# A change to a kernel

A Trainium2 kernel in raw Bass. Each change is traced through the code before it is run; then its result is given, and at the end why.

## The inputs

From the reference program:

~~~python
D_MODEL = 1024
BATCH = 1
SEQ = 2048
DEPTH = 1
N_MIXERS = 3
NORM_EPS = 1e-6
RW_HEAD = 64
RW_HEADS = D_MODEL // RW_HEAD
RW_WIDTH = RW_HEADS * RW_HEAD
RW_DECAY_RANK = 64
RW_AAA_RANK = 64
RW_VRES_RANK = 32
RW_GN_EPS = 64e-5
SSD_EXPAND = 2
SSD_WIDTH = SSD_EXPAND * D_MODEL
SSD_HEAD = 64
SSD_HEADS = SSD_WIDTH // SSD_HEAD
SSD_GROUPS = 8
SSD_STATE = 128
SSD_CONV = 4
SSD_CHUNK = 128
SSD_CONV_DIM = SSD_WIDTH + 2 * SSD_GROUPS * SSD_STATE
SB_HEAD = 64
SB_HEADS = D_MODEL // SB_HEAD
SB_WIDTH = SB_HEADS * SB_HEAD
SB_BLOCK = 128
SB_SCALE = 1.0 / math.sqrt(SB_HEAD)
MIX_WIDTH = D_MODEL
CONV_WIDTH = MIX_WIDTH // 2
ATTN_HEADS = 8
HEAD_DIM = (MIX_WIDTH - CONV_WIDTH) // ATTN_HEADS
ATTN_WIDTH = ATTN_HEADS * HEAD_DIM
CONV_K = 3
DILATED_CONFIGS = ((128, 1), (512, 4), (2048, 16))
Q_BLOCK = 128
NUM_BUCKETS = 32
MAX_DISTANCE = 1024
EPS = 1e-6
NEG = -1e30
_drawn_inputs = setup_inputs
def setup_inputs(seed=0):
    out = dict(first_inputs(seed))
    for name, value in second_inputs(seed + 1).items():
        if name != "x":
            out[name + "_2"] = value
    return out
def setup_inputs(seed=0):
    import zlib
    import numpy as np
    out = dict(_drawn_inputs(seed))
    spreads = {}
    factors = {'l0_w_up': 4.522,
     'l0_gn_b': 8.0,
     'conv_b_2': 8.0,
     'q_norm_w_2': 8.0,
     'k_norm_w_2': 8.0,
     'rel_bias_2': 3.568}
    for name, (base, spread) in spreads.items():
        noise = np.random.default_rng([zlib.crc32(name.encode()), seed]).standard_normal(out[name].shape)
        drawn = base * np.exp(spread * noise) if base else spread * noise
        out[name] = __import__('jax').numpy.asarray(drawn.astype(out[name].dtype))
    for name, factor in factors.items():
        out[name] = (out[name] * factor).astype(out[name].dtype)
    return out
~~~

## The kernel

This version passes the check below. Parts that the changes do not touch are left out, as marked.

~~~python
import math
from contextlib import ExitStack
import numpy as np
import concourse.bass as bass
from concourse import mybir
F32 = mybir.dt.float32
F16 = mybir.dt.float16
ALU = mybir.AluOpType
ACT = mybir.ActivationFunctionType
AX = mybir.AxisListType
ds = bass.ds
T = 2048
D = 1024
KT = D // 128
HALF = T // 2
HB = HALF // 512
RANK = 64
EPS = 1e-6
VEC_NAMES = ["norm1", "mu_r", "mu_k", "mu_v", "mu_g", "mu_w", "mu_a", "w0", "a0", "k_k", "k_a", "r_k",
             "gn_w", "gn_b", "norm2"]
V = {n: KT * i for i, n in enumerate(VEC_NAMES)}
NVEC = KT * len(VEC_NAMES)
# ... lines 23 to 29 left out
HEADS = 8
DH = 64
OROW = HEADS * (DH + 2)
VROW = HEADS * (DH + 1)
class Semaphores:
    def __init__(self, nc, scope):
        self.nc, self.made = nc, []
        scope.callback(self.clear)
    def new(self, name):
        self.made.append(self.nc.alloc_semaphore(name))
        return self.made[-1]
    def clear(self):
        self.nc.clear_and_free_semaphores(self.made)
        self.nc.all_engine_barrier()
def firm_wait(eng, sem, value, passed):
    eng.wait_ge(sem, value)
    eng.sem_inc(passed, 1)
class Place:
    def __init__(self, eng, sems, per, t, ahead=1, lag=0):
        self.eng, self.sems, self.per, self.t, self.ahead, self.sent = eng, sems, per, t, ahead, {}
# ... lines 50 to 66 left out
    def did(self, ins, name, by=1):
# ... lines 68 to 74 left out
def product_parts(w_hi, w_lo, x_hi, x_lo):
    return ((w_hi, x_hi), (w_hi, x_lo), (w_lo, x_hi))
def norm_phase(nc, name, src, h, gain, rel_bias, onehot, lines, skew, s_skew):
    NB = T // 512
    with ExitStack() as c:
        sems = Semaphores(nc, c)
        sq = [c.enter_context(nc.sbuf_tensor(f"{name}_sq{i}", [128, 512], F32)) for i in range(4)]
        ones = c.enter_context(nc.sbuf_tensor(f"{name}_ones", [128, 128], F32))
        s_ones = sems.new(f"{name}_ones")
        var = c.enter_context(nc.sbuf_tensor(f"{name}_var", [128, T], F32))
        rstd = c.enter_context(nc.sbuf_tensor(f"{name}_rstd", [128, T], F32))
        total = [c.enter_context(nc.psum_tensor(f"{name}_total{i}", [128, 512], F32)) for i in range(NB)]
        loaded = [sems.new(f"{name}_loaded{k}") for k in range(KT)]
        squared = sems.new(f"{name}_squared")
        summed = sems.new(f"{name}_summed")
        meaned = sems.new(f"{name}_meaned")
        rooted = sems.new(f"{name}_rooted")
        inverted = sems.new(f"{name}_inverted")
        rb = c.enter_context(nc.sbuf_tensor(f"{name}_rb", [BUCKETS + 1, HEADS], F32))
        hot = c.enter_context(nc.sbuf_tensor(f"{name}_hot", [BUCKETS + 1, len(DILATIONS), SKEW], F32))
        flat = c.enter_context(nc.sbuf_tensor(f"{name}_flat", [HEADS, len(DILATIONS), SKEW], F32))
        line_ps = [c.enter_context(nc.psum_tensor(f"{name}_line{g}", [128, 512], F32)) for g in range(len(DILATIONS))]
        s_neg, s_bias, s_line, s_flat, s_lines = (sems.new(f"{name}_{n}") for n in ("neg", "bias", "line", "flat",
                                                                                    "lines"))
        block = c.enter_context(nc.Block())
        @block.gpsimd
        def _(pool):
            pool.memset(ones[:], 1.0).then_inc(s_ones, 1)
            pool.memset(rb[:], NEG).then_inc(s_neg, 1)
            pool.wait_ge(s_neg, 1)
            pool.dma_start(rb[0:BUCKETS, :], rel_bias).then_inc(s_bias, 16)
            pool.dma_start(hot[:], onehot).then_inc(s_bias, 16)
            pool.wait_ge(s_flat, len(DILATIONS))
            pool.dma_start(lines.rearrange("(g n) x -> n g x", n=HEADS), flat[:]).then_inc(s_lines, 16)
            pool.wait_ge(s_lines, 16)
            for g in range(len(DILATIONS)):
                heads = slice(g * HEADS, (g + 1) * HEADS)
                pool.dma_start(skew[heads].rearrange("n (p x) -> n p x", x=SKEW),
                               lines[heads].unsqueeze(1).to_broadcast([HEADS, 128, SKEW])).then_inc(s_skew, 16)
        @block.sync
        def _(sp):
            for k in range(KT):
                if src is not None:
                    sp.dma_start(h[:, k, :], src[:, k, :]).then_inc(loaded[k], 16)
        @block.scalar
        def _(act):
            for b in range(NB):
                for k in range(KT):
                    n = b * KT + k
                    if src is not None:
                        act.wait_ge(loaded[k], 16)
                    if n >= 4:
                        act.wait_ge(summed, n - 3)
                    act.activation(sq[n % 4][:], h[:, k, 512 * b:512 * b + 512], ACT.Square).then_inc(squared, 1)
            for b in range(NB):
                act.wait_ge(meaned, b + 1)
                act.activation(rstd[:, 512 * b:512 * b + 512], var[:, 512 * b:512 * b + 512],
                               ACT.Sqrt).then_inc(rooted, 1)
        @block.tensor
        def _(pe):
            pe.wait_ge(s_ones, 1)
            pe.wait_ge(s_bias, 32)
            for g in range(len(DILATIONS)):
                pe.matmul(line_ps[g][0:HEADS, 0:SKEW], rb[:], hot[:, g, :], start=True, stop=True).then_inc(s_line, 1)
            for b in range(NB):
                for k in range(KT):
                    pe.wait_ge(squared, b * KT + k + 1)
                    pe.matmul(total[b][:], ones[:], sq[(b * KT + k) % 4][:],
                              start=k == 0, stop=k == KT - 1).then_inc(summed, 1)
        @block.vector
        def _(dve):
            for g in range(len(DILATIONS)):
                dve.wait_ge(s_line, g + 1)
                dve.tensor_copy(flat[:, g, :], line_ps[g][0:HEADS, 0:SKEW]).then_inc(s_flat, 1)
            for b in range(NB):
                dve.wait_ge(summed, KT * (b + 1))
                dve.tensor_scalar(var[:, 512 * b:512 * b + 512], total[b][:], 1.0 / D, EPS,
                                  ALU.mult, ALU.add).then_inc(meaned, 1)
            for b in range(NB):
                col = slice(512 * b, 512 * b + 512)
                dve.wait_ge(rooted, b + 1)
                dve.reciprocal(var[:, col], rstd[:, col]).then_inc(inverted, 1)
                dve.wait_ge(inverted, b + 1)
# ... lines 158 to 233 stand in the diff
        def sb(n, shape, dt=F32):
            return c.enter_context(nc.sbuf_tensor(f"pj_{n}", shape, dt))
        def sem(n):
            return sems.new(f"pj_{n}")
        QT = T // 4
        x_lo = [sb(f"x_lo{i}", [128, KT, QT], F32R) for i in range(2)]
        x_hi = [sb(f"x_hi{i}", [128, KT, QT], F32R) for i in range(2)]
        x = [sb(f"x{i}", [128, QT]) for i in range(2)]
        w = sb("w", [128, KT, 128])
        w_lo = sb("w_lo", [128, KT, KT, 128], F32R)
        w_hi = sb("w_hi", [128, KT, KT, 128], F32R)
        out_sb = [sb(f"out{i}", [128, QT]) for i in range(2)]
        scaled = sb("scaled", [128, QT])
        ps = [c.enter_context(nc.psum_tensor(f"pj_ps{i}", [128, QT], F32)) for i in range(2)]
        s_diff, s_x, s_x_hi, s_x_lo, s_w_hi, s_w_lo = (sem(n) for n in ("diff", "x", "x_hi", "x_lo", "w_hi", "w_lo"))
        s_w = sem("w")
        s_mm, s_ps_free, s_sig = sem("mm"), sem("ps_free"), sem("sig")
        s_out, s_scaled = [sem(f"out{i}") for i in range(2)], sem("scaled")
        block = c.enter_context(nc.Block())
        w_cols = w_in.rearrange("(k p) n -> p k n", p=128)
# ... lines 254 to 261 left out
        def next_input(q, r, last):
# ... lines 263 to 265 left out
            return k, quarter, q * PER + (KT + r), (q + (r // KT + 1) // 4) * KT + (V["mu_r"] + k)
# ... lines 267 to 271 left out
        def _(pool):
            def difference(k, quarter, n):
                t0 = quarter * QT
                pool.wait_ge(s_x_lo, n)
                pool.tensor_tensor(x[k % 2][:], h[:, k, t0:t0 + QT], h[:, k, t0 + 1:t0 + QT + 1],
                                   ALU.subtract).then_inc(s_diff, 1)
            def body(q, r, last):
                if at := next_input(q, r, last):
                    difference(at[0], at[1], at[2] + 1)
            pool.sem_inc(s_x_lo, 2)
            for k in range(KT):
                difference(k, 0, k + 1)
            blocks(pool, body)
        @block.vector
        def _(dve):
            def mix(k, quarter, n, column):
                i, t0 = quarter % 2, quarter * QT
                dve.wait_ge(s_diff, n + 1)
                dve.scalar_tensor_tensor(x[k % 2][:], x[k % 2][:], vec[:, ds(column, 1)],
                                         h[:, k, t0 + 1:t0 + QT + 1], ALU.mult, ALU.add).then_inc(s_x, 1)
                dve.wait_ge(s_x_hi, n + 1)
                dve.tensor_tensor(x_lo[i][:, k, :], x[k % 2][:], x_hi[i][:, k, :],
                                  ALU.subtract).then_inc(s_x_lo, 1)
            def weights(q, j):
                dve.wait_ge(s_w_hi, q * KT + (j + 1))
                dve.tensor_tensor(w_lo[:, j], w[:], w_hi[:, j], ALU.subtract).then_inc(s_w_lo, 1)
            def body(q, r, last):
# ... lines 299 to 302 left out
                if last:
                    i = r % 2
                    dve.wait_ge(s_sig, r + 1)
                    dve.tensor_tensor(out_sb[i][:], ps[i][:], out_sb[i][:], ALU.mult).then_inc(s_ps_free, 1)
# ... lines 307 to 313 left out
        def _(sp):
            sp.sem_inc(s_mm, 1)
            sp.sem_inc(s_w_lo, 1)
            with sp.Fori(0, 4) as q:
                for j in range(KT):
                    sp.wait_ge(s_w_lo, q * KT + (j + 1))
                    sp.dma_start(w[:], w_cols[:, :, ds(q * D + j * 128, 128)]).then_inc(s_w, 16)
        @block.tensor
        def _(pe):
            def body(q, r, last):
# ... lines 324 to 326 left out
                if r < KT:
                    pe.wait_ge(s_w_lo, q * KT + (j + 2))
                pe.wait_ge(s_ps_free, q * PER + (r + 1))
                for k in range(KT):
                    parts = product_parts(w_hi[:, j, k, :], w_lo[:, j, k, :], x_hi[e][:, k, :], x_lo[e][:, k, :])
                    for m, (wp, xp) in enumerate(parts):
                        mm = pe.matmul(ps[i][:], wp, xp, start=k == 0 and m == 0,
                                       stop=k == KT - 1 and m == len(parts) - 1)
                mm.then_inc(s_mm, 1)
            blocks(pe, body)
        @block.scalar
        def _(act):
            def high(k, quarter, n, _):
                act.wait_ge(s_x, n + 1)
                act.copy(x_hi[quarter % 2][:, k, :], x[k % 2][:]).then_inc(s_x_hi, 1)
            def weights(q, j):
                act.wait_ge(s_w, q * (16 * KT) + (16 * j + 16))
                act.copy(w_hi[:, j], w[:]).then_inc(s_w_hi, 1)
            def body(q, r, last):
# ... lines 346 to 350 left out
                act.wait_ge(s_mm, n + 2)
                act.wait_ge(s_out[i], q * (8 * PER) + (16 * (r // 2) + 16))
                if last:
                    act.activation(out_sb[i][:], ps[i][:], ACT.Sigmoid).then_inc(s_sig, 1)
                elif q == 1:
                    act.wait_ge(s_scaled, 16 * r)
                    act.copy(out_sb[i][:], ps[i][:])
                    act.activation(scaled[:], ps[i][:], ACT.Copy,
                                   scale=vec[:, V["k_k"] + r % KT:V["k_k"] + r % KT + 1]).then_inc(s_ps_free, 1)
# ... lines 360 to 378 left out
def rwkv_low_rank(nc, h, vec, w_in, w_up, a_up, proj):
    with ExitStack() as c:
        sems = Semaphores(nc, c)
        def sb(n, shape, dt=F32):
            return c.enter_context(nc.sbuf_tensor(f"lr_{n}", shape, dt))
        def sem(n):
            return sems.new(f"lr_{n}")
# ... lines 386 to 391 left out
        ps = [c.enter_context(nc.psum_tensor(f"lr_ps{i}", [128, HALF], F32)) for i in range(2)]
        s_diff, s_xs, s_mm, s_ps_free, s_small = (sem(n) for n in ("diff", "xs", "mm", "ps_free", "small"))
        s_out = [sem(f"out{i}") for i in range(2)]
        block = c.enter_context(nc.Block())
        w_cols = w_in.rearrange("(k p) n -> p k n", p=128)
        proj_rows = proj.rearrange("q (j p) t -> q p j t", p=128)
        @block.gpsimd
        def _(pool):
            for r in range(2):
                for hv in range(2):
                    for k in range(KT):
                        n = (2 * r + hv) * KT + k
                        if n >= 2:
                            pool.wait_ge(s_xs, n - 1)
                        pool.tensor_tensor(diff[n % 2][:], h[:, k, hv * HALF:hv * HALF + HALF],
                                           h[:, k, hv * HALF + 1:hv * HALF + HALF + 1],
                                           ALU.subtract).then_inc(s_diff, 1)
        @block.vector
        def _(dve):
            for r in range(2):
                for hv in range(2):
                    if r > 0:
                        dve.wait_ge(s_mm, hv + 1)
                    for k in range(KT):
                        n = (2 * r + hv) * KT + k
                        m = V["mu_w"] + r * KT + k
                        dve.wait_ge(s_diff, n + 1)
                        dve.scalar_tensor_tensor(xs[hv][:, k, :], diff[n % 2][:], vec[:, m:m + 1],
                                                 h[:, k, hv * HALF + 1:hv * HALF + HALF + 1],
                                                 ALU.mult, ALU.add).then_inc(s_xs, 1)
        @block.sync
        def _(sp):
            sp.dma_start(lo_w[:], w_cols[:, :, 4 * D:4 * D + 2 * RANK]).then_inc(s_small, 16)
            sp.dma_start(up[0][:], w_up).then_inc(s_small, 16)
            sp.dma_start(up[1][:], a_up).then_inc(s_small, 16)
# ... lines 427 to 526 left out
        self.eng, self.sems, self.per, self.t = eng, sems, per, t
# ... lines 528 to 534 left out
    def did(self, ins, name, by=1):
        ins.then_inc(self.sems[name], by)
def rwkv_recurrence(nc, proj, yT, vec, consts, gn_row):
    with ExitStack() as c:
        sems = Semaphores(nc, c)
        def sb(n, shape, dt=F32):
            return c.enter_context(nc.sbuf_tensor(f"rw_{n}", shape, dt))
# ... lines 542 to 552 left out
        sq, am, bt, kt, rk, bv = (sb(n, tile) for n in ("sq", "am", "bt", "kt", "rk", "bv"))
# ... lines 554 to 599 left out
        block = c.enter_context(nc.Block())
        p_view = proj.rearrange("q (j p) t -> q p j t", p=128)
        y_view = yT.rearrange("(j p) t -> p j t", p=128)
        TILES = T // 128
# ... lines 604 to 1177 left out
def output_projection(nc, name, src, y, w_out, residual, dst):
    per = dict(w0=16, w1=16, w_hi=2, w_lo=2, res0=32, res1=32, out0=32, out1=32, mm=4, sum=4)
    with ExitStack() as c:
        sems = Semaphores(nc, c)
        def sb(n, shape, dt=F32):
            return c.enter_context(nc.sbuf_tensor(f"{name}_{n}", shape, dt))
        S = {n: sems.new(f"{name}_{n}") for n in per}
        s_y = [sems.new(f"{name}_y{k}") for k in range(4)]
        s_y_hi, s_y_lo = sems.new(f"{name}_y_hi"), sems.new(f"{name}_y_lo")
        y_hi, y_lo = (sb(n, [128, KT, T], F32R) for n in ("y_hi", "y_lo"))
        w = [sb(f"w{i}", [128, KT, 128]) for i in range(2)]
        w_hi = [sb(f"w_hi{i}", [128, KT, 128], F32R) for i in range(2)]
        w_lo = [sb(f"w_lo{i}", [128, KT, 128], F32R) for i in range(2)]
        res = [sb(f"res{i}", [128, HALF]) for i in range(2)]
        out = [sb(f"out{i}", [128, HALF]) for i in range(2)]
        ps = [c.enter_context(nc.psum_tensor(f"{name}_ps{i}", [128, HALF], F32)) for i in range(2)]
        block = c.enter_context(nc.Block())
        w_cols = w_out.rearrange("(k p) n -> p k n", p=128)
        res_v = residual.rearrange("(j p) t -> j p t", p=128)
        dst_v = dst.rearrange("(j p) t -> j p t", p=128)
# ... lines 1198 to 1204 left out
        def part(dram, c2, i, hv):
# ... lines 1206 to 1219 left out
        def _(sp):
# ... lines 1221 to 1237 left out
            for n in range(LOADED):
                if n >= 4:
                    sp.wait_ge(s_y_lo, n - 3)
                sp.dma_start(stage[n % 4][:], src[128 * (n // 2):128 * (n // 2) + 128,
                                                  HALF * (n % 2):HALF * (n % 2) + HALF]).then_inc(s_y[n % 4], 16)
            sp.wait_ge(s_y_lo, LOADED)
# ... lines 1244 to 1247 left out
        def _(act):
# ... lines 1249 to 1251 left out
            def store(at, c2, i):
                for hv in range(2):
                    at.need("sum", 2 * i + hv + 1)
                    at.did(act.dma_start(part(dst_v, c2, i, hv), out[hv][:]), f"out{hv}", 16)
            for n in range(2 * KT):
                if n < LOADED:
                    act.wait_ge(s_y[n % 4], 16 * (n // 4 + 1))
                act.copy(at_half(y_hi, n), value(n)).then_inc(s_y_hi, 1)
# ... lines 1260 to 1263 left out
        def _(pe):
            with pe.Fori(0, PAIRS) as c2:
                at = Place(pe, S, per, c2)
                for i in range(2):
                    at.need("w_lo", i + 1)
                    for hv in range(2):
                        if i:
                            at.need("sum", hv + 1)
                        else:
                            at.prev("sum", 3 + hv)
                        for k in range(KT):
                            if i == 0 and hv == 0:
                                pe.wait_ge(s_y_lo, 2 * k + 2)
                            parts = product_parts(w_hi[i], w_lo[i], y_hi, y_lo)
                            for m, (wp, yp) in enumerate(parts):
                                for b in range(HB):
                                    t0 = HALF * hv + 512 * b
                                    last = pe.matmul(ps[hv][:, 512 * b:512 * b + 512], wp[:, k, :],
                                                     yp[:, k, t0:t0 + 512], start=k == 0 and m == 0,
                                                     stop=k == KT - 1 and m == len(parts) - 1)
                        at.did(last, "mm")
                at.end()
        @block.vector
        def _(dve):
            def split(at, i):
                at.need("w_hi", i + 1)
                at.did(dve.tensor_tensor(w_lo[i][:], w[i][:], w_hi[i][:], ALU.subtract), "w_lo")
            def add(at, c2, i):
                for hv in range(2):
                    at.need("mm", 2 * i + hv + 1)
                    at.need(f"res{hv}", 16 * (i + 1))
                    if i:
                        at.need(f"out{hv}", 16)
                    else:
                        at.prev(f"out{hv}", 32)
                    at.did(dve.tensor_tensor(out[hv][:], ps[hv][:], res[hv][:], ALU.add), "sum")
            for n in range(2 * KT):
# ... lines 1301 to 1306 stand in the diff
    order = (2, 0, 1, 3)
    per = dict(w0=32, w1=32, w_hi=4, w_lo=4, mm=8, gc=2, zu=2, tap0=1, tap1=1, tap2=1, gb=2, sig=2, sil=2, yc=1,
               out=16)
    with ExitStack() as c:
        sems = Semaphores(nc, c)
        def sb(n, shape, dt=F32):
            return c.enter_context(nc.sbuf_tensor(f"cv_{n}", shape, dt))
        S = {n: sems.new(f"cv_{n}") for n in (*per, "passed")}
        s_zero = sems.new("cv_zero")
        w = [sb(f"w{i}", [128, KT, 128]) for i in range(2)]
        w_hi = [sb(f"w_hi{i}", [128, KT, 128], F32R) for i in range(2)]
        w_lo = [sb(f"w_lo{i}", [128, KT, 128], F32R) for i in range(2)]
        gc, conv = sb("gc", [128, T]), sb("conv", [128, T])
        sig = gc
        zu = sb("zu", [128, T + 2])
        vec = sb("vec", [128, 4, CB])
        ps = [c.enter_context(nc.psum_tensor(f"cv_ps{i}", [128, HALF], F32)) for i in range(4)]
        block = c.enter_context(nc.Block())
        w_cols = w_in.rearrange("(k p) n -> p k n", p=128)
        def half(hv, shift=0):
            return slice(HALF * hv + shift, HALF * hv + HALF + shift)
# ... lines 1328 to 1336 left out
        def _(sp):
            for n in per:
                sp.sem_inc(S[n], per[n])
            with sp.Fori(0, CB) as g:
                at = Place(sp, S, per, g)
                for m in range(4):
                    at.settle()
                    if m < 2:
                        at.prev("mm", 2 * m + 6)
# ... lines 1346 to 1350 left out
        def _(pe):
            with pe.Fori(0, CB) as g:
                at = Place(pe, S, per, g)
                for m in range(4):
                    at.need("w_lo", m + 1)
                    for hv in range(2):
# ... lines 1357 to 1360 left out
                        for k in range(KT):
                            parts = product_parts(w_hi[m % 2], w_lo[m % 2], h2_hi, h2_lo)
# ... lines 1363 to 1371 left out
        def _(act):
# ... lines 1373 to 1392 left out
            act.dma_start(vec[:], cvec).then_inc(s_zero, 16)
# ... lines 1394 to 1396 left out
        def _(pool):
            pool.memset(zu[:, 0:1], 0.0).then_inc(s_zero, 1)
            pool.memset(zu[:, T + 1:T + 2], 0.0).then_inc(s_zero, 1)
# ... lines 1400 to 1403 left out
                at.did(dve.tensor_tensor(w_lo[m % 2][:], w[m % 2][:], w_hi[m % 2][:], ALU.subtract), "w_lo")
# ... lines 1405 to 1436 left out
def attention_projections(nc, h2_hi, h2_lo, w_in, qk, v_rows, gains, headsum, z_gate):
# ... lines 1438 to 1440 left out
    with ExitStack() as c:
        sems = Semaphores(nc, c)
        def sb(n, shape, dt=F32):
            return c.enter_context(nc.sbuf_tensor(f"at_{n}", shape, dt))
# ... lines 1445 to 1447 left out
        w_hi, w_lo = (sb(n, [128, 2, KT, 128], F32R) for n in ("w_hi", "w_lo"))
        sq, root = ([sb(f"{n}{i}", [128, HALF]) for i in range(2)] for n in ("sq", "root"))
        out = [[sb(f"out{i}{hv}", [128, 4, 4, DH + 1]) for hv in range(2)] for i in range(2)]
        gain = sb("gain", [128, 2])
        ps = [c.enter_context(nc.psum_tensor(f"at_ps{i}", [128, HALF], F32)) for i in range(2)]
        ms = [c.enter_context(nc.psum_tensor(f"at_ms{i}", [128, HALF], F32)) for i in range(2)]
        block = c.enter_context(nc.Block())
        w_cols = w_in.rearrange("(k p) n -> p k n", p=128)
# ... lines 1456 to 1539 left out
        def _(pool):
            for i in range(2):
                for hv in range(2):
                    pool.wait_ge(S[f"out{i}{hv}"], 16 * (3 * PAIRS + 1))
                    pool.memset(out[i][hv][:, :, :, DH:DH + 1], 1.0).then_inc(s_one, 1)
# ... lines 1545 to 1588 left out
                at.did(dve.tensor_tensor(w_lo[:, i], w[i][:], w_hi[:, i], ALU.subtract), "w_lo")
# ... lines 1590 to 1605 left out
                            at.did(dve.tensor_scalar(root[hv][:], ms[hv][:], 1.0 / DH, EPS, ALU.mult, ALU.add), "var")
# ... lines 1607 to 1659 left out
def window_attention(nc, qk_dram, v_rows, skew, s_skew, ident, partial):
    NG = len(DILATIONS)
    STEPS, TILES = window_steps()
    NS = len(STEPS)
    NV, NO = 8, 6
    with ExitStack() as c:
        sems = Semaphores(nc, c)
        def sb(n, shape, dt=F32):
            return c.enter_context(nc.sbuf_tensor(f"wa_{n}", shape, dt))
        def sem(n):
            return sems.new(f"wa_{n}")
# ... lines 1671 to 1685 left out
        s_out = [sem(f"out{i}") for i in range(NO)]
        s_stage, s_scores, s_reduced, s_exps, s_turned, s_weights, s_values, s_copied = (
            sem(n) for n in ("stage", "scores", "reduced", "exps", "turned", "weights", "values", "copied"))
        block = c.enter_context(nc.Block())
# ... lines 1690 to 1698 left out
        def store(sp, t):
            g, w, col, q0, k0, parts = STEPS[t]
            dil = DILATIONS[g]
            sp.wait_ge(s_copied, 2 * t + 2)
            sp.dma_start(partial[g, q0:q0 + dil * (QB - 1) + 1:dil, :],
                         ob[t % NO][:].rearrange("p h e -> p (h e)")).then_inc(s_out[t % NO], 16)
# ... lines 1705 to 1828 left out
            def weights(t, n):
                g, w, col, q0, k0, parts = STEPS[t]
                pair = 4 * t + n
                dve.wait_ge(s_turned, pair + 1)
                if pair >= 2:
                    dve.wait_ge(s_values, pair - 1)
                if all(rows == 128 for _, rows, _ in parts):
                    last = dve.tensor_copy(pt[pair % 2][:, :, 0:len(parts), :], P_PS[pair % 2][:, :, 0:len(parts), :])
                else:
                    for k, (_, rows, _) in enumerate(parts):
                        last = dve.tensor_copy(pt[pair % 2][0:rows, :, k, :], P_PS[pair % 2][0:rows, :, k, :])
                last.then_inc(s_weights, 1)
# ... lines 1841 to 1854 left out
        def _(act):
            def exps(t, n):
                g, w, col, q0, k0, parts = STEPS[t]
# ... lines 1858 to 1862 left out
                for m in range(2):
                    h = 2 * n + m
                    last = act.activation(p[u % 2][:, jj, m, 0:w], sc[u % 2][:, jj, m, 0:w], ACT.Exp,
                                          bias=ob[t % NO][:, h, DH + 1:DH + 2], scale=-1.0)
                last.then_inc(s_exps, 1)
            def copy(t, hf):
                act.wait_ge(s_values, 4 * t + 2 * hf + 2)
                act.copy(ob[t % NO][:, 4 * hf:4 * hf + 4, 0:DH + 1],
                         O_PS[hf][:, 0:4 * (DH + 1)].rearrange("p (h e) -> p h e", e=DH + 1)).then_inc(s_copied, 1)
# ... lines 1872 to 1881 left out
def merge_attention(nc, partial, z_gate, y2, ident):
    NG = len(DILATIONS)
    with ExitStack() as c:
        sems = Semaphores(nc, c)
        def sb(n, shape, dt=F32):
            return c.enter_context(nc.sbuf_tensor(f"mg_{n}", shape, dt))
        S = {n: sems.new(f"mg_{n}") for n in (*MG_PER, "passed")}
        in_per = dict(in0=16, in1=16, z0=16, z1=16)
        SI = {n: sems.new(f"mg_{n}") for n in in_per}
        SI["passed"] = S["passed"]
        part = [sb(f"part{i}", [128, NG, HEADS, DH + 2]) for i in range(2)]
        z = [sb(f"z{i}", [128, CB, 128]) for i in range(2)]
        prod = [sb(f"prod{i}", [128, NG, HEADS, DH]) for i in range(2)]
        top, tot, inv = sb("top", [128, HEADS]), sb("tot", [128, HEADS]), sb("inv", [128, HEADS])
        e, ed = sb("e", [128, NG, HEADS]), sb("ed", [128, NG, HEADS])
        ps = [c.enter_context(nc.psum_tensor(f"mg_ps{i}", [128, CB, 128], F32)) for i in range(2)]
        block = c.enter_context(nc.Block())
# ... lines 1899 to 1921 left out
        def _(act):
            for at, pin, par, t0 in tiles(act):
                at.need("low")
                at.prev1("wg")
                at.did(act.activation(e[:], ed[:], ACT.Exp), "e")
# ... lines 1927 to 1935 left out
                at.did(dve.tensor_tensor(ed[:], spread(top[:]), m, ALU.subtract), "low")
# ... lines 1937 to 1954 left out
        def _(pool):
            for at, pin, par, t0 in tiles(pool):
                at.need("prod")
                at.did(pool.tensor_tensor(prod[par][:, 0], prod[par][:, 0], prod[par][:, 1], ALU.add), "o1")
                at.need("o1")
                at.did(pool.tensor_tensor(prod[par][:, 0], prod[par][:, 0], prod[par][:, 2], ALU.add), "o2")
        @block.tensor
        def _(pe):
            for at, pin, par, t0 in tiles(pe):
                at.need("o2")
                at.prev("gated")
                for j in range(CB):
                    last = pe.transpose(ps[par][:, j, :], prod[par][:, 0, 2 * j:2 * j + 2, :]
                                        .rearrange("p h d -> p (h d)"), ident)
                at.did(last, "tr")
def build(nc, xT, vecs, gn_row, consts, w_in, w_up, a_up, w_out, w_in2, cvec, gains, rel_bias, onehot, w_out2, outT,
          dbg=None):
    NG = len(DILATIONS)
    def dram(n, shape):
        if dbg and n in dbg:
            return dbg[n]
        return nc.dram_tensor(n, shape, F32, kind="Internal").ap()
    proj, yT, x2T = dram("proj", (7, D, T)), dram("yT", (D, T)), dram("x2T", (D, T))
    y_conv, z_gate = dram("y_conv", (CW, T)), dram("z_gate", (CW, T))
    qk_dram, v_rows = dram("qk_dram", (2, CW, T)), dram("v_rows", (T, VROW))
    lines = dram("lines", (NG * HEADS, SKEW))
    skew, partial = dram("skew", (NG * HEADS, 128 * SKEW)), dram("partial", (NG, T, OROW))
    with ExitStack() as c:
        sems = Semaphores(nc, c)
        vec = c.enter_context(nc.sbuf_tensor("vec", [128, NVEC], F32))
        basic = c.enter_context(nc.sbuf_tensor("basic", [128, 256], F32))
        s_const, s_skew = sems.new("s_const"), sems.new("s_skew")
        with nc.Block() as block:
            @block.sync
            def _(sp):
                sp.dma_start(vec[:], vecs).then_inc(s_const, 16)
                sp.dma_start(basic[:], consts[:, 0:256]).then_inc(s_const, 16)
                sp.wait_ge(s_const, 32)
        ident, headsum = basic[:, 0:128], basic[:, 128:256]
        with ExitStack() as c1:
            h = c1.enter_context(nc.sbuf_tensor("h", [128, KT, T + 1], F32))
            s_zero = Semaphores(nc, c1).new("s_zero")
            with nc.Block() as block:
                @block.gpsimd
                def _(pool):
                    pool.memset(h[:, :, 0:1], 0.0).then_inc(s_zero, 1)
                    pool.wait_ge(s_zero, 1)
            norm_phase(nc, "n1", xT.rearrange("(k p) t -> p k t", p=128), h[:, :, 1:T + 1],
                       vec[:, V["norm1"]:V["norm1"] + KT], rel_bias, onehot, lines, skew, s_skew)
# ... lines 2004 to 2015 stand in the diff
        with ExitStack() as c4:
            y2 = c4.enter_context(nc.sbuf_tensor("y2", [128, CB, T], F32))
            merge_attention(nc, partial, z_gate, y2, ident)
            output_projection(nc, "o2", y_conv, y2, w_out2, x2T, outT)
def kernel(**inputs):
    import concourse.bacc as bacc
    from concourse.bass_utils import run_bass_kernel_spmd
    a = {k: np.asarray(v) for k, v in inputs.items()}
    order = [a["l0_norm"], *(a["l0_mu"][i] for i in (0, 2, 3, 5, 1, 4)), a["l0_w0"], a["l0_a0"], a["l0_k_k"],
             a["l0_k_a"], a["l0_r_k"].reshape(-1), a["l0_gn_w"], a["l0_gn_b"], a["norm_w_2"]]
    conv = np.concatenate([a["conv_w_2"], a["conv_b_2"][None]])
    arrays = dict(
        xT=a["x"][0].T,
        vecs=np.stack(order).reshape(-1, KT, 128).transpose(2, 0, 1).reshape(128, -1),
        gn_row=a["l0_gn_w"][None], consts=shape_constants(),
        w_in=a["l0_w_in"], w_up=a["l0_w_up"], a_up=a["l0_a_up"], w_out=a["l0_w_out"], w_in2=a["w_in_2"],
        cvec=conv.reshape(4, CB, 128).transpose(2, 0, 1),
        gains=np.stack([np.tile(a["q_norm_w_2"], 2), np.tile(a["k_norm_w_2"], 2)], 1),
        rel_bias=a["rel_bias_2"], onehot=bucket_constants(), w_out2=a["w_out_2"],
# ... lines 2035 to 2037 left out
    aps = {k: nc.dram_tensor(k, v.shape, F32, kind="ExternalInput").ap() for k, v in arrays.items()}
    outT = nc.dram_tensor("outT", (D, T), F32, kind="ExternalOutput").ap()
    build(nc, **aps, outT=outT)
    r = run_bass_kernel_spmd(nc, [arrays], core_ids=[0])
    return np.ascontiguousarray(r.results[0]["outT"].T)[None]
~~~

## The check

Each version is built for the chip and then run in the instruction-level simulator with its race detector on. The run must end, and the outputs must be finite and agree with the reference within bounds. A version can fail by a data race, a semaphore race, a deadlock, NaN or inf, wrong values, a read of memory that it has not written, or a refusal by the build. The simulator fills memory that was never written with NaN and refuses most reads of bytes that still belong to an earlier tile.

## Change 1, to the kernel above

~~~diff
--- before.py
+++ after.py
@@ -158,76 +158,6 @@
                 for k in range(KT):
                     dve.scalar_tensor_tensor(h[:, k, col], h[:, k, col], gain[:, k:k + 1], var[:, col],
                                              ALU.mult, ALU.mult)
-def split_norm_phase(nc, name, src, h_hi, h_lo, gain):
-    NB = T // 512
-    with ExitStack() as c:
-        sems = Semaphores(nc, c)
-        h = [c.enter_context(nc.sbuf_tensor(f"{name}_h{i}", [128, KT, 512], F32)) for i in range(2)]
-        sq = [c.enter_context(nc.sbuf_tensor(f"{name}_sq{i}", [128, 512], F32)) for i in range(4)]
-        ones = c.enter_context(nc.sbuf_tensor(f"{name}_ones", [128, 128], F32))
-        s_ones = sems.new(f"{name}_ones")
-        var, rstd = (c.enter_context(nc.sbuf_tensor(f"{name}_{n}", [128, T], F32)) for n in ("var", "rstd"))
-        total = [c.enter_context(nc.psum_tensor(f"{name}_total{i}", [128, 512], F32)) for i in range(NB)]
-        loaded = [sems.new(f"{name}_loaded{b}") for b in range(NB)]
-        squared, summed, meaned, rooted, inverted, scaled, high, low = (
-            sems.new(f"{name}_{n}") for n in ("squared", "summed", "meaned", "rooted", "inverted", "scaled", "high",
-                                              "low"))
-        block = c.enter_context(nc.Block())
-        def cols(b):
-            return slice(512 * b, 512 * b + 512)
-        @block.gpsimd
-        def _(pool):
-            pool.memset(ones[:], 1.0).then_inc(s_ones, 1)
-        @block.sync
-        def _(sp):
-            for b in range(NB):
-                if b >= 2:
-                    sp.wait_ge(low, KT * (b - 1))
-                sp.dma_start(h[b % 2][:], src[:, :, cols(b)]).then_inc(loaded[b], 16)
-        @block.scalar
-        def _(act):
-            def squares(b):
-                act.wait_ge(loaded[b], 16)
-                for k in range(KT):
-                    n = b * KT + k
-                    if n >= 4:
-                        act.wait_ge(summed, n - 3)
-                    act.activation(sq[n % 4][:], h[b % 2][:, k, :], ACT.Square).then_inc(squared, 1)
-            squares(0)
-            for b in range(NB):
-                act.wait_ge(meaned, b + 1)
-                act.activation(rstd[:, cols(b)], var[:, cols(b)], ACT.Sqrt).then_inc(rooted, 1)
-                if b == 0:
-                    squares(1)
-                for k in range(KT):
-                    act.wait_ge(scaled, b * KT + k + 1)
-                    act.copy(h_hi[:, k, cols(b)], h[b % 2][:, k, :]).then_inc(high, 1)
-                if 1 <= b and b + 1 < NB:
-                    squares(b + 1)
-        @block.tensor
-        def _(pe):
-            pe.wait_ge(s_ones, 1)
-            for b in range(NB):
-                for k in range(KT):
-                    pe.wait_ge(squared, b * KT + k + 1)
-                    pe.matmul(total[b][:], ones[:], sq[(b * KT + k) % 4][:],
-                              start=k == 0, stop=k == KT - 1).then_inc(summed, 1)
-        @block.vector
-        def _(dve):
-            for b in range(NB):
-                dve.wait_ge(summed, KT * (b + 1))
-                dve.tensor_scalar(var[:, cols(b)], total[b][:], 1.0 / D, EPS, ALU.mult, ALU.add).then_inc(meaned, 1)
-                dve.wait_ge(rooted, b + 1)
-                dve.reciprocal(var[:, cols(b)], rstd[:, cols(b)]).then_inc(inverted, 1)
-                dve.wait_ge(inverted, b + 1)
-                for k in range(KT):
-                    part = h[b % 2][:, k, :]
-                    dve.scalar_tensor_tensor(part, part, gain[:, k:k + 1], var[:, cols(b)],
-                                             ALU.mult, ALU.mult).then_inc(scaled, 1)
-                for k in range(KT):
-                    dve.wait_ge(high, b * KT + k + 1)
-                    dve.tensor_tensor(h_lo[:, k, cols(b)], h[b % 2][:, k, :], h_hi[:, k, cols(b)],
-                                      ALU.subtract).then_inc(low, 1)
 def rwkv_projections(nc, h, vec, w_in, proj):
     with ExitStack() as c:
         sems = Semaphores(nc, c)
@@ -1301,6 +1231,215 @@
                 dve.wait_ge(s_y_hi, n + 1)
                 dve.tensor_tensor(at_half(y_lo, n), value(n), at_half(y_hi, n), ALU.subtract).then_inc(s_y_lo, 1)
             pairs(dve, split, add)
+def normed_output(nc, src, w_out, residual, dst, gain, h2_hi, h2_lo, early_hi, early_lo):
+    NB, BANKS, RING = T // 512, 6, 3
+    STEPS = NB * KT
+    with ExitStack() as c:
+        sems = Semaphores(nc, c)
+        def sb(n, shape, dt=F32):
+            return c.enter_context(nc.sbuf_tensor(f"no_{n}", shape, dt))
+        def sem(n):
+            return sems.new(f"no_{n}")
+        w = [sb(f"w{i}", [128, KT, 128]) for i in range(2)]
+        w_hi, w_lo = ([sb(f"{n}{i}", [128, KT, 128], F32R) for i in range(RING)] for n in ("w_hi", "w_lo"))
+        y_hi, y_lo = (sb(n, [128, KT, 512], F32R) for n in ("y_hi", "y_lo"))
+        res = [sb(f"res{i}", [128, 512]) for i in range(RING)]
+        acc, ones = sb("acc", [128, 512]), sb("ones", [128, 128])
+        sq = [sb(f"sq{i}", [128, 512]) for i in range(2)]
+        eps = sb("eps", [128, 1])
+        ps = [c.enter_context(nc.psum_tensor(f"no_ps{i}", [128, 512], F32)) for i in range(BANKS)]
+        var = [c.enter_context(nc.psum_tensor(f"no_var{i}", [128, 512], F32)) for i in range(2)]
+        s_w = [sem(f"w{i}") for i in range(2)]
+        s_y, s_out = ([sem(f"{n}{k}") for k in range(KT)] for n in ("y", "out"))
+        s_res = [sem(f"res{i}") for i in range(RING)]
+        (s_ones, s_w_hi, s_w_lo, s_y_hi, s_y_lo, s_y_free, s_mm, s_sum, s_square, s_acc, s_total, s_log, s_inv,
+         s_scaled, s_high) = (sem(n) for n in (
+             "ones", "w_hi", "w_lo", "y_hi", "y_lo", "y_free", "mm", "sum", "square", "acc", "total", "log", "inv",
+             "scaled", "high"))
+        block = c.enter_context(nc.Block())
+        w_cols = w_out.rearrange("(k p) n -> p k n", p=128)
+        src_v, res_v, dst_v = (a.rearrange("(j p) t -> p j t", p=128) for a in (src, residual, dst))
+        def cols(b):
+            return slice(512 * b, 512 * b + 512)
+        def y_in(b, k):
+            return early_hi[:, k, cols(b)]
+        def x2(b, j):
+            return early_lo[:, j, cols(b)]
+        @block.sync
+        def _(sp):
+            def load_w(n):
+                if n >= 2:
+                    sp.wait_ge(s_w_lo, n - 1)
+                j = n % KT
+                sp.dma_start(w[n % 2][:], w_cols[:, :, 128 * j:128 * j + 128]).then_inc(s_w[n % 2], 16)
+            def load_y(b, k):
+                sp.dma_start(y_in(b, k), src_v[:, k, cols(b)]).then_inc(s_y[k], 16)
+            def load_res(n):
+                sp.dma_start(res[n % RING][:], res_v[:, n % KT, cols(n // KT)]).then_inc(s_res[n % RING], 16)
+            def store(n):
+                b, j = n // KT, n % KT
+                sp.wait_ge(s_sum, n + 1)
+                sp.dma_start(dst_v[:, j, cols(b)], x2(b, j)).then_inc(s_out[j], 16)
+                if n + RING < STEPS:
+                    load_res(n + RING)
+            load_w(0)
+            for k in range(KT):
+                load_y(0, k)
+                if k == 3:
+                    load_w(1)
+            for n in range(RING):
+                load_res(n)
+            for n in range(STEPS):
+                if n + 2 < STEPS:
+                    load_w(n + 2)
+                if n % KT == 0 and n + KT < STEPS:
+                    for k in range(KT):
+                        load_y(n // KT + 1, k)
+                if n:
+                    store(n - 1)
+            store(STEPS - 1)
+            for j in range(KT):
+                sp.wait_ge(s_out[j], 16 * NB)
+        @block.gpsimd
+        def _(pool):
+            pool.memset(ones[:], 1.0).then_inc(s_ones, 1)
+            pool.memset(eps[:], EPS).then_inc(s_ones, 1)
+            for b in range(NB):
+                for j in range(1, KT):
+                    n = b * KT + j
+                    pool.wait_ge(s_square, n + 1)
+                    if j > 1:
+                        pool.wait_ge(s_acc, (KT - 1) * b + j - 1)
+                    pool.tensor_tensor(acc[:], acc[:], sq[n % 2][:], ALU.add).then_inc(s_acc, 1)
+        @block.scalar
+        def _(act):
+            def weights(n):
+                if n >= RING:
+                    act.wait_ge(s_mm, n - RING + 1)
+                act.wait_ge(s_w[n % 2], 16 * (n // 2 + 1))
+                act.copy(w_hi[n % RING][:], w[n % 2][:]).then_inc(s_w_hi, 1)
+            def y_high(b, k):
+                if b:
+                    if k == KT - 1:
+                        act.wait_ge(s_mm, KT * b)
+                    else:
+                        act.wait_ge(s_y_free, (KT - 1) * (b - 1) + k + 1)
+                act.wait_ge(s_y[k], 16 * (b + 1))
+                act.copy(y_hi[:, k, :], y_in(b, k)).then_inc(s_y_hi, 1)
+            def square(n):
+                b, j = n // KT, n % KT
+                act.wait_ge(s_sum, n + 1)
+                if j == 0:
+                    act.wait_ge(s_total, b)
+                    target = acc
+                else:
+                    act.wait_ge(s_acc, (KT - 1) * b + max(j - 2, 0))
+                    target = sq[n % 2]
+                act.activation(target[:], x2(b, j), ACT.Square).then_inc(s_square, 1)
+            def root(b):
+                act.wait_ge(s_total, b + 1)
+                act.activation(var[b % 2][:], var[b % 2][:], ACT.Ln, scale=1.0 / D, bias=eps[:]).then_inc(s_log, 1)
+                act.wait_ge(s_log, b + 1)
+                act.activation(var[b % 2][:], var[b % 2][:], ACT.Exp, scale=-0.5).then_inc(s_inv, 1)
+            def high(b, k):
+                act.wait_ge(s_scaled, KT * b + k + 1)
+                act.copy(h2_hi[:, k, cols(b)], x2(b, k)).then_inc(s_high, 1)
+            act.preload_act_table_set("natural_log_exp_and_others")
+            weights(0)
+            for k in range(KT):
+                y_high(0, k)
+            weights(1)
+            for n in range(STEPS):
+                b, j = n // KT, n % KT
+                if n + 2 < STEPS:
+                    weights(n + 2)
+                if n:
+                    square(n - 1)
+                if b and j == 1:
+                    root(b - 1)
+                if b and 2 <= j < 6:
+                    high(b - 1, 2 * (j - 2))
+                    high(b - 1, 2 * (j - 2) + 1)
+                if j == KT - 1 and b + 1 < NB:
+                    for k in range(KT):
+                        y_high(b + 1, k)
+            square(STEPS - 1)
+            root(NB - 1)
+            for k in range(KT):
+                high(NB - 1, k)
+        @block.tensor
+        def _(pe):
+            def total(b):
+                pe.wait_ge(s_acc, (KT - 1) * (b + 1))
+                if b >= 2:
+                    pe.wait_ge(s_scaled, KT * (b - 1))
+                pe.matmul(var[b % 2][:], ones[:], acc[:], start=True, stop=True).then_inc(s_total, 1)
+            pe.wait_ge(s_ones, 2)
+            for n in range(STEPS):
+                b, j = n // KT, n % KT
+                pe.wait_ge(s_w_lo, n + 1)
+                if n >= BANKS:
+                    pe.wait_ge(s_sum, n - BANKS + 1)
+                for k in range(KT):
+                    if j == 0:
+                        pe.wait_ge(s_y_lo, n + k + 1)
+                    parts = product_parts(w_hi[n % RING][:, k, :], w_lo[n % RING][:, k, :], y_hi[:, k, :], y_lo[:, k, :])
+                    for m, (wp, yp) in enumerate(parts):
+                        last = pe.matmul(ps[n % BANKS][:], wp, yp, start=k == 0 and m == 0,
+                                         stop=k == KT - 1 and m == len(parts) - 1)
+                    if j == KT - 1 and k < KT - 1:
+                        last.then_inc(s_y_free, 1)
+                last.then_inc(s_mm, 1)
+                if b and j == 0:
+                    total(b - 1)
+            total(NB - 1)
+        @block.vector
+        def _(dve):
+            def weights(n):
+                dve.wait_ge(s_w_hi, n + 1)
+                dve.tensor_tensor(w_lo[n % RING][:], w[n % 2][:], w_hi[n % RING][:], ALU.subtract).then_inc(s_w_lo, 1)
+            def y_low(b, k):
+                dve.wait_ge(s_y_hi, KT * b + k + 1)
+                dve.tensor_tensor(y_lo[:, k, :], y_in(b, k), y_hi[:, k, :], ALU.subtract).then_inc(s_y_lo, 1)
+            def add(n):
+                b, j = n // KT, n % KT
+                dve.wait_ge(s_mm, n + 1)
+                dve.wait_ge(s_res[n % RING], 16 * (n // RING + 1))
+                dve.tensor_tensor(x2(b, j), ps[n % BANKS][:], res[n % RING][:], ALU.add).then_inc(s_sum, 1)
+            def scale(b, k):
+                dve.wait_ge(s_inv, b + 1)
+                dve.wait_ge(s_out[k], 16 * (b + 1))
+                dve.scalar_tensor_tensor(x2(b, k), x2(b, k), gain[:, k:k + 1], var[b % 2][:],
+                                         ALU.mult, ALU.mult).then_inc(s_scaled, 1)
+            def low(b, k):
+                dve.wait_ge(s_high, KT * b + k + 1)
+                dve.tensor_tensor(h2_lo[:, k, cols(b)], x2(b, k), h2_hi[:, k, cols(b)], ALU.subtract)
+            weights(0)
+            for k in range(KT):
+                y_low(0, k)
+            weights(1)
+            for n in range(STEPS):
+                b, j = n // KT, n % KT
+                if n + 2 < STEPS:
+                    weights(n + 2)
+                if n:
+                    add(n - 1)
+                if b and 2 <= j < 6:
+                    scale(b - 1, 2 * (j - 2))
+                    scale(b - 1, 2 * (j - 2) + 1)
+                if b and 3 <= j < 7:
+                    low(b - 1, 2 * (j - 3))
+                    low(b - 1, 2 * (j - 3) + 1)
+                if j == KT - 1 and b + 1 < NB:
+                    for k in range(KT):
+                        y_low(b + 1, k)
+            add(STEPS - 1)
+            scale(NB - 1, 0)
+            scale(NB - 1, 1)
+            for k in range(KT):
+                low(NB - 1, k)
+                if k + 2 < KT:
+                    scale(NB - 1, k + 2)
 CW = D // 2
 CB = CW // 128
 def conv_branch(nc, h2_hi, h2_lo, w_in, cvec, y2):
@@ -2004,12 +2143,13 @@
             rwkv_projections(nc, h, vec, w_in, proj)
             rwkv_low_rank(nc, h, vec, w_in, w_up, a_up, proj)
         rwkv_recurrence(nc, proj, yT, vec, consts, gn_row)
-        output_projection(nc, "o1", yT, None, w_out, xT, x2T)
         with ExitStack() as c3:
             with ExitStack() as c4:
+                with nc.sbuf_tensor("early_hi", [128, KT, T], F32) as early_hi:
+                    with nc.sbuf_tensor("early_lo", [128, KT, T], F32) as early_lo:
+                        pass
                 h2_hi, h2_lo = (c4.enter_context(nc.sbuf_tensor(n, [128, KT, T], F32R)) for n in ("h2_hi", "h2_lo"))
-                split_norm_phase(nc, "n2", x2T.rearrange("(k p) t -> p k t", p=128), h2_hi, h2_lo,
-                                 vec[:, V["norm2"]:V["norm2"] + KT])
+                normed_output(nc, yT, w_out, xT, x2T, vec[:, V["norm2"]:V["norm2"] + KT], h2_hi, h2_lo, early_hi, early_lo)
                 conv_branch(nc, h2_hi, h2_lo, w_in2, cvec, y_conv)
                 attention_projections(nc, h2_hi, h2_lo, w_in2, qk_dram, v_rows, gains, headsum, z_gate)
             window_attention(nc, qk_dram, v_rows, skew, s_skew, ident, partial)
~~~

### Trace

1. The diff in order.
- Hunk 1 removes `split_norm_phase`.
- Hunk 2 adds `normed_output`: SBUF w, w_hi/w_lo, y_hi/y_lo, res, acc, ones, sq, eps; PSUM `no_ps0..5` and `no_var0..1`; semaphores s_w[2], s_y[8], s_out[8], s_res[3] and fifteen more.
- Hunk 3 drops the "o1" projection, allocates and leaves `early_hi` and `early_lo`, allocates `h2_hi` and `h2_lo`, and calls `normed_output`.

2. Space. Bytes per partition: h2 pair 131072, w 8192, w_hi/w_lo 24576, y_hi/y_lo 32768, res 6144, acc 2048, ones 512, sq 4096, eps 4 (32 if padded), vec 480, basic 1024. The sum is 210944 with the padding. The Trainium skill's SBUF page gives about 208 KiB usable, so about 1,900 remain. PSUM takes 6 + 2 = 8 banks of 2 KiB, exactly all. It fits.

3. Aliases. `early_lo` is allocated while `early_hi` is live, so the two are disjoint. After both are left, h2_hi and h2_lo of equal size should take the same places in the same order. Are the shared bytes safe? `y_in(b, k)` is read by act `y_high` and DVE `y_low`. `high(b, k)` overwrites it only after `s_scaled`, which follows that y_low in DVE order and through PE's `s_y_lo` wait, mm, s_sum and s_inv. `low` writes over `x2(b, k)` at identical positions after `s_high`. Matmuls of later phases read the F32R names, written by `high` and `low`. This closes at `act.wait_ge(s_scaled, KT * b + k + 1)`.

4. Weight ring. `weights(n)` on act waits s_mm >= n-2, so w_hi[n%3] is free of matmul n-3. `load_w(n)` waits s_w_lo >= n-1, so both readers of w[n%2] at n-2 are done. That wait also follows act's wait on s_w[n%2], so only one load per s_w semaphore is in flight. Trip n=2: s_w_lo >= 1. Trip n=31: s_w_lo >= 30. Clean.

5. y_hi and y_lo. Block 1, k=0 waits s_y_free >= 1; k=6 waits 7; k=7 waits s_mm >= 8. PE increments s_y_free seven times at j=7. DVE's y_low follows s_y_hi. PE at n=8 waits s_y_lo >= 9..16. Clean.

6. ps and var banks. PE at n=6 waits s_sum >= 1, before bank 0 is reused. `add` reads after s_mm >= n+1. `total(2)` writes var[0] after s_scaled >= 8, so all of scale(0) has read it, and those reads came after s_inv. Act's in-place Ln then Exp is separated by s_log. DVE takes one PSUM input in `add` and one in `scale`. eps is set before s_ones = 2; act reaches it through PE's wait and s_total. No bank conflict appears.

7. Sum of squares. square(8b) writes acc after s_total >= b. Pool's j=1 waits s_square >= 8b+2. square with j=3 reuses sq[1] after s_acc >= 7b+1, the add for j=1. j=1 waits 7b. total(b) waits 7(b+1). Clean.

8. Deadlock? At n=8: PE runs matmul 8, then total(0) waits s_acc >= 7. Act at step 8 runs weights(10), needing s_mm >= 8, then square(7), needing s_sum >= 8. DVE step 8 runs add(7) after matmul 7. Act step 9: weights(11) needs s_mm >= 9, square(8) needs s_total >= 1, then root(0). DVE step 10 scales after s_inv >= 1; act's high(0,0) follows add(9) and the scale. At the end, scale 0 and 1 precede low 0, then they alternate. No cycle.

9. res. `load_res(n+3)` is issued after s_sum >= n+1, which follows DVE's wait on s_res[n%3]. One load per semaphore is in flight. Clean.

10. s_y[k]. Is only one load in flight per semaphore? SP issues load_w(0), load_y(0,0..3), load_w(1), load_y(0,4..7) and three res loads. Then, at n=0, `load_w(n + 2)` waits s_w_lo >= 1, and `load_y(n // KT + 1, k)` follows for all k. s_w_lo = 1 comes from `weights(0)`, which act and DVE run before any y_high or y_low. It needs only w[0]. Nothing makes SP wait for s_y[7] of block 0 or for act's consumption of it. So load_y(0,7) and load_y(1,7) can both be outstanding on s_y[7] while act waits for 16.

11. Does queue order save it? The Trainium skill's DMA page says that completion is not FIFO per issuing engine. It also says that when two DMAs in flight share a semaphore, increments from the later one can fill the earlier one's count. It calls for one semaphore per in-flight slot. Here the 16 can be made up of both loads' increments, and act would then copy unlanded bytes of y_in(0,7). The destinations differ (cols 0 and cols 1), so the writes themselves do not collide, but the wait is ambiguous.

12. Middle trip, n=8: load_w(10) needs s_w_lo >= 9, from weights(8) at DVE step 6. y_high(1,k) runs at act step 7, after its weights(9). SP's store(6), at its step 7, needs s_sum >= 7 from add(6). DVE issues add(6) in step 7 ahead of y_low(1). Again load_y(2,k) is not ordered after act's wait for 32. The last such trip is n=16 for block 3.

13. s_out[k]. DVE step 10 runs add(9) before scale(0,0) and scale(0,1), which wait s_out >= 16. SP's store(8) needs only s_sum >= 9, so store(8) may increment s_out[0] before DVE's wait on store(0) has passed. store(9) does the same to s_out[1]. SP never waits for store(0). For k=2, scale comes at step 11 after add(10), so store(10) can overlap it. For k=4, scale comes at step 12 after add(11), while store(12) needs add(12), later in DVE order, so k=4 is ordered. The overlap covers k=0, 1 and 2.

14. Other semaphores used by DMA in the printed passing code: output_projection reloads s_y[n % 4] only after s_y_lo >= n-3, norm_phase has a separate `loaded[k]` for each load, and its two s_bias DMAs are waited for as a total of 32. Those sites leave no intermediate target open to a second load, so they do not bear on whether the new pattern is tolerated.

15. Weighing. Space, banks, rings, aliases and deadlock close. The `s_y[k]` waits for block 0 can be met by increments of block 1's load. The missing order is present on every schedule, though wrong data would need an unlucky one. The first finding expected is a semaphore race on s_y. The remaining doubt is whether the detector treats same-queue DMA increments as ordered. The riskiest access otherwise is the x2 and h2_lo alias, closed by `dve.wait_ge(s_high, KT * b + k + 1)`.

Verdict before the run: it fails with a semaphore race (chance of passing: 33 in 100).

### Result

The version failed with a semaphore race.

~~~text
SemaphoreRace: SP (I-27665) increments semaphore 104:no_y0 from 16 to 32 and is not ordered after Activation (I-27938)'s wait for it >= 16, which can be met by SP (I-27651) (incremented it to 16) and also by this update: on hardware the wait may pass after either.
~~~

## Trying a fix

Step 10 found this fault: no_y0 is s_y[0], SP's increment from 16 to 32 is load_y(1, 0), and Activation's wait for 16 is in y_high(0, 0). The patch mends it, and also orders step 13's `s_out[0..2]`.

~~~diff
--- before.py
+++ after.py
@@ -1274,4 +1274,6 @@
                 sp.dma_start(w[n % 2][:], w_cols[:, :, 128 * j:128 * j + 128]).then_inc(s_w[n % 2], 16)
             def load_y(b, k):
+                if b:
+                    sp.wait_ge(s_y_hi, KT * (b - 1) + k + 1)
                 sp.dma_start(y_in(b, k), src_v[:, k, cols(b)]).then_inc(s_y[k], 16)
             def load_res(n):
@@ -1280,4 +1282,6 @@
                 b, j = n // KT, n % KT
                 sp.wait_ge(s_sum, n + 1)
+                if b:
+                    sp.wait_ge(s_out[j], 16 * b)
                 sp.dma_start(dst_v[:, j, cols(b)], x2(b, j)).then_inc(s_out[j], 16)
                 if n + RING < STEPS:
~~~

`s_y_hi` at `KT * (b - 1) + k + 1` puts each reload after act's wait. SP's wait on `s_out[j]` puts each store after the increments that `scale` counts. At n=8 SP waits for y_high(1, 7), which needs matmul 7; its weights and residuals are already issued, so no cycle forms, and n=16 repeats this. No space is added. The doubt left is a hidden fault in the aliased `early_lo` and `h2_lo` or in values. Chance of passing: 85 in 100.

The patched version passed the check.

The run confirms that the reported race on `no_y0` is gone and that the feared second fault did not show. The patched version was not run on a chip. The patch cures the shared-count pattern on `s_y`. For j of 3 to 7 the `s_out` hunk adds order not needed. Given up is part of the prefetch of y: SP holds each later load until ACT's `y_high` of the previous block.

## Why change 1 failed

The deciding rule is that an increment which a wait did not count must be ordered after that wait, or after the increments that the wait counted. The message states the first form. The Trainium skill's DMA page gives the physical basis. Before the change, `loaded[b]` gave each load of the norm its own semaphore, and `output_projection` reloaded `s_y[n % 4]` only after `sp.wait_ge(s_y_lo, n - 3)`.

A chip could be harmed: engine completions of both loads may sum to 16 while part of block 0 has not landed, so `y_high` copies stale bytes. That effect was not run.

The trace in hindsight. The forecast before the first run was right. Steps 10 and 11 decided it, using k=7 as the example; the message names the semaphore of k=0. Step 13's "SP never waits for store(0)" is false as written. The closing loop waits for `s_out[j]` >= 64.

The result settles step 15's doubt for `s_y`: issue from one queue did not excuse the second increment, because it places that increment neither after ACT's wait nor after the increment that the wait counted. Step 13's `s_out[0..2]` pattern was never reported. The patched version orders it as well, so its pass does not show what the check would say of that pattern alone. The skill page denies FIFO completion per issuing engine, so queue order would not protect the `s_y` waits of block 0 on a chip. No deciding step rested on left-out lines.

To carry over. When a load or a store increments a semaphore on which another engine waits for an earlier count, check that its increment is ordered after that wait, or after the increments that the wait counted. Either order is enough, by whatever chain of waits it comes. A wait that paces another buffer, here `w`, does not by itself give that order.
